# A change to a kernel

A Trainium2 kernel in raw Bass. Each change is traced through the code before it is run; then its result is given, and at the end why.

## The inputs

From the reference program:

~~~python
D_MODEL = 1024
BATCH = 1
SEQ = 1024
DEPTH = 1
D_PLE = 256
CONV_WIDTH = 4
NORM_EPS = 1e-6
RG_WIDTH = D_MODEL // 2
RG_BLOCKS = 8
RG_BLOCK = RG_WIDTH // RG_BLOCKS
RG_C = 8.0
GDN_HEADS = 8
GDN_DK = 128
GDN_DV = 128
GDN_KEY = GDN_HEADS * GDN_DK
GDN_VAL = GDN_HEADS * GDN_DV
GDN_CHUNK = 64
S5_WIDTH = D_MODEL // 2
S5_GROUP = 16
S5_GROUPS = S5_WIDTH // S5_GROUP
S5_STATE = 64
D_MIX = RG_WIDTH + GDN_VAL + S5_WIDTH
N_IN = 2 * RG_WIDTH + 2 * GDN_KEY + 2 * GDN_VAL + 2 * GDN_HEADS + 2 * S5_WIDTH
_first_inputs = first_inputs
_narrow_inputs = first_inputs
DEPTH_2 = 2
GRID_W = 64
CTX_LEN = 256
EPS = 1e-6
LSTM_HEADS = 4
LSTM_DIM = 128
LSTM_WIDTH = LSTM_HEADS * LSTM_DIM
LSTM_CONV = 5
LSTM_CHUNK = 128
ATTN_HEADS = 8
ATTN_KV_HEADS = 2
ATTN_GROUP = ATTN_HEADS // ATTN_KV_HEADS
ATTN_DIM = 64
ATTN_WINDOW = 128
ATTN_BLOCK = 128
ROPE_BASE = 10000.0
AB_IN = sum(AB_SPLITS)
AB_OFFSETS = tuple(sum(AB_SPLITS[:i + 1]) for i in range(len(AB_SPLITS) - 1))
def setup_inputs(seed=0):
    out = dict(first_inputs(seed))
    for name, value in second_inputs(seed + 1).items():
        if name != "x":
            out[name + "_2"] = value
    return out
def setup_inputs(seed=0):
    import zlib
    import numpy as np
    out = dict(_drawn_inputs(seed))
    spreads = {}
    factors = {'norm_mix_g_2': 4.158,
     'norm_ffn_g_2': 3.122,
     'ab_conv_w_2': 7.857,
     'ab_head_g_2': 8.0,
     'gm_ln_g_2': 3.088,
     'gm_ln_b_2': 3.931,
     'gm_b_s_2': 3.008}
    for name, (base, spread) in spreads.items():
        noise = np.random.default_rng([zlib.crc32(name.encode()), seed]).standard_normal(out[name].shape)
        drawn = base * np.exp(spread * noise) if base else spread * noise
        out[name] = jnp.asarray(drawn.astype(out[name].dtype))
    for name, factor in factors.items():
        out[name] = (out[name] * factor).astype(out[name].dtype)
    return out
~~~

## The kernel

This version passes the check below. Parts that the changes do not touch are left out, as marked.

~~~python
from contextlib import ExitStack
import numpy as np
import concourse.bass as bass
from concourse import mybir
F32 = mybir.dt.float32
I32 = mybir.dt.int32
U32 = mybir.dt.uint32
ALU = mybir.AluOpType
ACT = mybir.ActivationFunctionType
AX = mybir.AxisListType
P = 128
SEQ = 1024
D = 1024
NT = SEQ // P
KD = D // P
BANK = 512
EPS = 1e-6
RG_W, GDN_W, S5_W = 512, 1024, 512
HEADS = 8
# ... lines 20 to 23 left out
        self.eng, self.sem, self.n, self.off = eng, sem, 0, 0
# ... lines 25 to 40 left out
class Stage:
    def __init__(self, nc, name):
        self.nc, self.name, self.ctx, self.sems = nc, name, ExitStack(), []
    def sb(self, name, shape, dt=F32):
        return self.ctx.enter_context(self.nc.sbuf_tensor(f"{self.name}_{name}", shape, dt))
    def sem(self, name):
        self.sems.append(self.nc.alloc_semaphore(f"{self.name}_{name}"))
        return self.sems[-1]
# ... lines 49 to 51 left out
    def block(self):
        self.ctx.callback(self.clear)
        return self.ctx.enter_context(self.nc.Block())
# ... lines 55 to 62 left out
        s_g = st.sem("gains")
        block = st.block()
        @block.gpsimd
        def _(eng):
            step = Steps(eng, s_fill)
            for t, v in ((C.ident, 0.0), (C.ones, 1.0), (C.up_incl, 1.0), (C.low_incl, 1.0), (C.eps, EPS)):
                step(eng.memset(t[:, :], v))
            step(eng.memset(C.cond[:, :, :], 0.0))
            step = Steps(eng, s_sel)
            sel = eng.affine_select
            step(sel(out=C.ident[:, :], in_=C.ident[:, :], compare_op=ALU.not_equal, fill=1.0, base=0,
                     pattern=[[-1, P]], channel_multiplier=1))
            step(sel(out=C.up_incl[:, :], in_=C.up_incl[:, :], compare_op=ALU.is_ge, fill=0.0, base=0,
                     pattern=[[1, P]], channel_multiplier=-1))
            step(sel(out=C.low_incl[:, :], in_=C.low_incl[:, :], compare_op=ALU.is_ge, fill=0.0, base=0,
                     pattern=[[-1, P]], channel_multiplier=1))
        @block.sync
        def _(eng):
            with nc.allow_non_contiguous_dma(reason="one value per channel"):
                for i, name in enumerate(("norm_g", "ple_norm_g")):
                    eng.dma_start(C.gain[:, i, :], A[name][0].rearrange("(k p) -> p k", p=P)).then_inc(s_g, 16)
            eng.wait_ge(s_g, 32)
def stage_norm(nc, C, name, X, XT, gain, shift, nt=NT, src=None, rows_out=None, keep=None):
    with Stage(nc, name) as st:
        xn = st.sb("xn", [P, 2, D])
        junk = st.sb("junk", [P, D])
# ... lines 89 to 92 left out
        s_ssq, s_rms, s_rstd, s_xn = st.sem("ssq"), st.sem("rms"), st.sem("rstd"), st.sem("xn")
        s_tr, s_evv, s_eva = st.sem("turned"), st.sem("evac_v"), st.sem("evac_a")
        s_rows = [st.sem("rows0"), st.sem("rows1")]
        block = st.block()
        @block.sync
        def _(eng):
            if src is not None:
                for t in range(nt):
                    eng.dma_start(X[:, t, :], src[t * P:(t + 1) * P, :]).then_inc(s_load[t], 16)
            if rows_out is not None:
                for t in range(nt):
                    eng.wait_ge(s_xn, t + 1)
                    eng.dma_start(rows_out[t * P:(t + 1) * P, :], xn[:, t % 2, :]).then_inc(s_rows[t % 2], 16)
                for q in range(2):
                    eng.wait_ge(s_rows[q], 16 * (nt // 2))
# ... lines 108 to 131 left out
            def scale(t):
                eng.wait_ge(s_rms, t + 1)
                eng.reciprocal(rstd[:, t:t + 1], rms[:, t:t + 1]).then_inc(s_rstd, 1)
                eng.wait_ge(s_rstd, t + 1)
                if t >= 2:
                    eng.wait_ge(s_tr, 2 * (t - 1))
                    if rows_out is not None:
                        eng.wait_ge(s_rows[t % 2], 16 * (t // 2))
                eng.tensor_scalar(xn[:, t % 2, :], X[:, t, :], rstd[:, t:t + 1], None, ALU.mult).then_inc(s_xn, 1)
# ... lines 141 to 154 left out
        def _(eng):
            for t in range(nt):
                eng.wait_ge(s_xn, t + 1)
                for half in range(2):
                    if t >= 2:
                        eng.wait_ge((s_evv, s_eva)[half], t - 1)
                    for k in range(KD // 2):
                        ins = eng.transpose(C.ps[2 * (t % 2) + half][:, k * P:(k + 1) * P],
                                            xn[:, t % 2, (half * 4 + k) * P:(half * 4 + k + 1) * P], C.ident[:, :])
                    ins.then_inc(s_tr, 1)
TWO_PI = 6.283185307179586
def stage_in(nc, C, A, S, X, HT):
# ... lines 167 to 185 left out
    L, G, CG, N = 8, 32, 16, 64
    GB, NB, NP = 4, 8, 9
    S5_0, S5_P = 10, 4
    at_s5 = lambda n, off: (n - off - S5_0) // S5_P if n >= S5_0 + off and (n - off - S5_0) % S5_P == 0 and (n - off - S5_0) // S5_P < NB else None
    RT = RG_W // P
# ... lines 191 to 193 left out
    R = NT * HEADS
# ... lines 195 to 203 left out
    with Stage(nc, "pr") as st:
# ... lines 205 to 210 left out
        xn = o[:, 0:2, :]
        junk = sq
# ... lines 213 to 216 left out
        rows = st.sb("rows", [R, 5, P])
# ... lines 218 to 222 left out
        wr, bias, sc8 = st.sb("wr", [P, 2, RT, P]), st.sb("rgb", [P, 2, RT]), st.sb("sc8", [P, 2, RT])
# ... lines 224 to 228 left out
        mult = st.sb("mult", [P, P])
# ... lines 230 to 240 left out
        gl, gr, gs = (M[0:R, i, :, :].rearrange("p i c -> p (i c)") for i in range(3))
# ... lines 242 to 247 left out
        s_x = [st.sem(f"x{t}") for t in range(NT)]
        s_ssq, s_rms, s_rstd, s_xn, s_tr, s_evv, s_eva = (st.sem(s) for s in ("ssq", "rms", "rstd", "xn", "turned", "evac_v", "evac_a"))
# ... lines 250 to 260 left out
        s_par, s_bc, s_c, s_io, s_v, s_a = (st.sem(s) for s in ("par", "b", "c", "iota", "dve", "act"))
# ... lines 262 to 267 left out
        block = st.block()
# ... lines 269 to 273 left out
        def _(eng):
# ... lines 275 to 309 left out
            with nc.allow_non_contiguous_dma(reason="parameters by state and by channel"):
# ... lines 311 to 330 left out
                for x_, name in enumerate(("rg_w_a", "rg_w_x")):
                    for e in range(2):
                        src = A[name][0].rearrange("(t e) i j -> e i t j", e=2)[e]
# ... lines 334 to 340 left out
            for n in range(NS + 1):
# ... lines 342 to 349 left out
                if n == 5:
                    eng.wait_ge(s_abr, 1)
                    for j in range(4):
                        src = abr[32 * j:32 * j + HEADS, :].rearrange("h (t c) -> h t c", c=P)
# ... lines 354 to 412 left out
        def _(eng):
# ... lines 414 to 469 left out
            def c_turn():
                eng.wait_ge(s_c, 64)
                for t in range(4):
                    for i, ps in enumerate((bV, bW)):
                        src = cload[:, t, 2 * i:2 * i + 2, :].rearrange("p a n -> p (a n)")
# ... lines 475 to 550 left out
        def _(eng):
# ... lines 552 to 563 left out
            def evac(n):
# ... lines 565 to 611 left out
            def rg_sig(t):
# ... lines 613 to 616 left out
                for j in range(4):
                    r = ring["rg", t, j]
                    eng.wait_ge(s_mm, r + 1)
                    eng.activation(gates[:, j // 2, (j % 2) * BANK:(j % 2 + 1) * BANK], C.ps[r % NRING][:, :], ACT.Sigmoid,
                                   bias=bias[:, j // 2, t:t + 1]).then_inc(s_ev, 1)
# ... lines 622 to 745 left out
            def scale(t):
                eng.wait_ge(s_rms, t + 1)
                eng.reciprocal(rstd[:, t:t + 1], rms[:, t:t + 1]).then_inc(s_rstd, 1)
                eng.wait_ge(s_rstd, t + 1)
                if t >= 2:
                    eng.wait_ge(s_tr, 2 * (t - 1))
                eng.tensor_scalar(xn[:, t % 2, :], X[:, t, :], rstd[:, t:t + 1], None, ALU.mult).then_inc(s_xn, 1)
# ... lines 753 to 986 left out
def stage_gdn(nc, C, A, S, MIX, X):
    GH, B, NB = 4, 32, 4
    NU = 2 * NT
    HU = NU // 2
    units = [divmod(u, 2) for u in range(NU)]
    with Stage(nc, "gdn") as st:
# ... lines 993 to 1021 left out
        block = st.block()
# ... lines 1023 to 1058 left out
        def _(eng):
# ... lines 1060 to 1099 left out
            def inverse_load(u):
# ... lines 1101 to 1104 left out
                for x, tile in ((1, T), (2, TT)):
                    src = S.d["gblk"][x, s].rearrange("(u h b) (r c) -> u b r h c", h=GH, b=NB, r=B)[lu]
# ... lines 1107 to 1425 left out
def stage_outs(nc, C, A, S, MIX, X, first):
# ... lines 1427 to 1429 left out
    with Stage(nc, "outs") as st:
# ... lines 1431 to 1441 left out
        s_gn, s_par, s_w, s_x, s_gate, s_yr = (st.sem(x) for x in ("gain", "par", "w", "x", "gate", "yrg"))
# ... lines 1443 to 1448 left out
        block = st.block()
# ... lines 1450 to 1564 left out
        def _(eng):
# ... lines 1566 to 1577 left out
            def final(t):
                eng.wait_ge(s_z, ST_)
                eng.wait_ge(s_sig, 2 * t + 2)
                eng.tensor_tensor(sg[:, t % 2, :], sg[:, t % 2, :], z[:, t, :], ALU.mult).then_inc(s_sz, 1)
                eng.wait_ge(s_sz, t + 1)
                eng.tensor_tensor(MIX[:, 12 + t, :], sg[:, t % 2, :], gate[:, t, :], ALU.mult).then_inc(s_f5, 1)
# ... lines 1584 to 1605 left out
    def __init__(self, ctx, nc, S, name, rows, gain_row=None, room=None):
        self.rows = [(j, ps, ks, W) for j, (ps, ks, W) in enumerate(rows) if ks.stop <= self.NK]
        sb = lambda nm, shape: ctx.enter_context(nc.sbuf_tensor(f"{name}_{nm}", shape, F32))
        self.w = sb("firstw", [P, self.NK, BANK])
        self.s_w, self.gain_row, self.gain = S.early.sem(f"{name}_first"), gain_row, None
# ... lines 1611 to 1615 left out
        for _, ps, ks, W in self.rows:
# ... lines 1617 to 1625 left out
    def __init__(self, st, C, A, S, mod, gains, first, both, slots, parts=None):
        self.nc, self.C, self.A, self.S, self.mod, self.gains, self.first, self.both = st.nc, C, A, S, mod, gains, first, both
# ... lines 1628 to 1636 left out
    def rows(self, u):
        return 2 if u < self.both else 1
    def loads(self, eng):
        A, l = self.A, self.layer
# ... lines 1641 to 1682 left out
        ps = self.C.ps[7][:, 0:SHARE * n * 2].rearrange("p (k r) -> p k r", r=2)
# ... lines 1684 to 1700 left out
def stage_gemm(nc, C, A, name, srcs, H, mode, gain_row=None, turned=None, extra=None):
    NC_ = D // BANK
    ns = len(srcs)
    with Stage(nc, name) as st:
# ... lines 1705 to 1708 left out
        gain = st.sb("gain", [P, D]) if gain_row is not None else None
        s_t = st.sem("turnedrows")
        s_sg, s_v, s_ev, s_g = st.sem("sig"), st.sem("dve"), st.sem("evac"), st.sem("gain")
        md = ModColumns(st, C, A, *extra) if extra else None
        nq = 3 if md else 4
        block = st.block()
# ... lines 1715 to 1731 left out
        def _(eng):
            if md:
                md.norm_gains(eng)
# ... lines 1735 to 1754 left out
        def _(eng):
            if mode == "gate":
                for u in range(NC_ * NT):
                    eng.wait_ge(s_mm[0], u + 1)
                    if u >= 2:
                        eng.wait_ge(s_ev, u - 1)
                    eng.activation(tmp[:, u % 2, :], C.ps[(u % nq) * ns][:, :], ACT.Sigmoid).then_inc(s_sg, 1)
# ... lines 1762 to 1790 left out
SEVEN = (
# ... lines 1792 to 1802 left out
def stage_seven(nc, C, A, name, LT, rows, K, H, first, gained=False, room=None, extra=None, norm=None):
    K2, TH, NP = K // 2, NT // 2, len(SEVEN)
    with Stage(nc, name) as st:
# ... lines 1806 to 1808 left out
        gain, early = first.gain, [j for j, _, _, _ in first.rows]
# ... lines 1810 to 1813 left out
        if norm:
            XT, ngain, nshift, rows_out = norm
            pairs = ((C.ps[0], C.ps[1]), (C.ps[2], C.ps[7])) if md else ((C.ps[4], C.ps[5]), (C.ps[6], C.ps[7]))
            xn, junk = (wt[:, 4, :], wt[:, 5, :]), wt[:, 6, :]
            ssq, rms, rstd = (st.sb(x, [P, NT]) for x in ("ssq", "rms", "rstd"))
            s_ssq, s_rms, s_rstd, s_xn, s_tr, s_evv, s_eva = (st.sem(x) for x in ("ssq", "rms", "rstd", "xn", "turned", "evac_v", "evac_a"))
            s_rows = [st.sem("rows0"), st.sem("rows1")]
        bank = lambda p, t: C.ps[(TH * p + t) % nbk][:, :]
        block = st.block()
# ... lines 1823 to 1848 left out
        def _(eng):
            for kh, c in QUARTERS:
                for j, (ps, ks, W) in enumerate(rows):
                    if kh * K2 <= ks.start < (kh + 1) * K2 and not (c == 0 and j in early):
                        eng.dma_start(wt[ps, ks, half(c)], W[:, :, half(c)]).then_inc(s_w[c][j], 16)
            if md:
                md.loads(eng)
                md.store(eng)
            if norm and rows_out is not None:
                for t in range(NT):
                    eng.wait_ge(s_xn, t + 1)
                    eng.dma_start(rows_out[t * P:(t + 1) * P, :], xn[t % 2]).then_inc(s_rows[t % 2], 16)
                for q in range(2):
                    eng.wait_ge(s_rows[q], 16 * (NT // 2))
        @block.gpsimd
        def _(eng):
            if md:
                md.norm_gains(eng)
        @block.scalar
        def _(eng):
# ... lines 1869 to 1876 left out
            def evac(t):
                eng.wait_ge(s_tr, 2 * t + 2)
                for k in range(KD // 2, KD):
                    dst = XT[:, k, t * P:(t + 1) * P]
                    ps = pairs[t % 2][1][:, (k - KD // 2) * P:(k - KD // 2 + 1) * P]
                    if nshift is None:
                        ins = eng.activation(dst, ps, ACT.Copy, scale=ngain[:, k:k + 1])
                    else:
                        ins = eng.activation(dst, ps, ACT.Identity, bias=nshift[:, k:k + 1], scale=ngain[:, k:k + 1])
                ins.then_inc(s_eva, 1)
# ... lines 1887 to 1956 left out
        def _(eng):
# ... lines 1958 to 1994 left out
            def scale(t):
                eng.wait_ge(s_rms, t + 1)
                eng.reciprocal(rstd[:, t:t + 1], rms[:, t:t + 1]).then_inc(s_rstd, 1)
                eng.wait_ge(s_rstd, t + 1)
                if t >= 2:
                    eng.wait_ge(s_tr, 2 * (t - 1))
                    if rows_out is not None:
                        eng.wait_ge(s_rows[t % 2], 16 * (t // 2))
                eng.tensor_scalar(xn[t % 2], H[:, t, :], rstd[:, t:t + 1], None, ALU.mult).then_inc(s_xn, 1)
            def evac(t):
                eng.wait_ge(s_tr, 2 * t + 1)
                for k in range(KD // 2):
                    dst = XT[:, k, t * P:(t + 1) * P]
                    ps = pairs[t % 2][0][:, k * P:(k + 1) * P]
                    if nshift is None:
                        ins = eng.tensor_scalar(dst, ps, ngain[:, k:k + 1], None, ALU.mult)
                    else:
                        ins = eng.tensor_scalar(dst, ps, ngain[:, k:k + 1], nshift[:, k:k + 1], ALU.mult, ALU.add)
                ins.then_inc(s_evv, 1)
# ... lines 2014 to 2035 left out
def stage_rms_rows(nc, C, name, X, gain_row, src=None, dst=None):
    with Stage(nc, name) as st:
        gr = st.sb("gr", [P, D])
        junk = st.sb("junk", [P, D])
        ssq, rms, rstd = st.sb("ssq", [P, NT]), st.sb("rms", [P, NT]), st.sb("rstd", [P, NT])
        s_g, s_ssq, s_rms, s_v, s_x, s_st = (st.sem(x) for x in ("gain", "ssq", "rms", "dve", "x", "store"))
        s_load = [st.sem(f"loaded{t}") for t in range(NT)]
        block = st.block()
        @block.sync
        def _(eng):
            if src is not None:
                for t in range(NT):
                    eng.dma_start(X[:, t, :], src[t * P:(t + 1) * P, :]).then_inc(s_load[t], 16)
            eng.dma_start(gr[:, :], gain_row.partition_broadcast(P)).then_inc(s_g, 16)
            if dst is not None:
                for t in range(NT):
                    eng.wait_ge(s_x, t + 1)
                    eng.dma_start(dst[t * P:(t + 1) * P, :], X[:, t, :]).then_inc(s_st, 16)
                eng.wait_ge(s_st, 16 * NT)
        @block.scalar
        def _(eng):
            for t in range(NT):
                if src is not None:
                    eng.wait_ge(s_load[t], 16)
                eng.activation(junk[:, :], X[:, t, :], ACT.Square, accum_out=ssq[:, t:t + 1]).then_inc(s_ssq, 1)
                eng.wait_ge(s_ssq, t + 1)
                eng.activation(rms[:, t:t + 1], ssq[:, t:t + 1], ACT.Sqrt, bias=C.eps[:, 0:1], scale=1.0 / D).then_inc(s_rms, 1)
        @block.vector
        def _(eng):
            step = Steps(eng, s_v)
            eng.wait_ge(s_g, 16)
            for t in range(NT):
                eng.wait_ge(s_rms, t + 1)
                step(eng.reciprocal(rstd[:, t:t + 1], rms[:, t:t + 1]))
                eng.scalar_tensor_tensor(X[:, t, :], X[:, t, :], rstd[:, t:t + 1], gr[:, :], ALU.mult, ALU.mult).then_inc(s_x, 1)
# ... lines 2071 to 2076 left out
def stage_route(nc, C, name, HT, w_router, idx, gate, ahead):
    E, CAP = w_router.shape[1], 2 * SEQ // w_router.shape[1]
    RND = CAP // 8
    EQ, HP, NJ = 32, 64, NT // 2
    with Stage(nc, name) as st:
# ... lines 2082 to 2094 left out
        block = st.block()
        @block.gpsimd
        def _(eng):
            eng.memset(wr[:, :, :], 0.0).then_inc(s_z, 1)
            eng.memset(aff[:, :, :, :], 0.0).then_inc(s_z, 1)
            eng.memset(back[:, :], 0.0).then_inc(s_z, 1)
            eng.wait_ge(s_z, 3)
            eng.affine_select(out=back[:, :], in_=back[:, :], compare_op=ALU.not_equal, fill=1.0, base=1 - P,
                              pattern=[[1, P]], channel_multiplier=1).then_inc(s_z, 1)
        @block.sync
        def _(eng):
            eng.wait_ge(s_z, 1)
            with nc.allow_non_contiguous_dma(reason="short rows"):
                eng.dma_start(wr[:, :, 0:E], w_router.rearrange("(k p) e -> p k e", p=P)).then_inc(s_w, 16)
            ahead(eng)
        @block.tensor
        def _(eng):
# ... lines 2112 to 2128 left out
            eng.transpose(C.ps[3][:, HP:2 * HP], ixf[:, :], C.ident[0:HP, 0:HP]).then_inc(s_t2, 1)
# ... lines 2130 to 2133 left out
        def _(eng):
            eng.wait_ge(s_d, 1)
            eng.activation(aff[:, :, :, 0:E], aff[:, :, :, 0:E], ACT.Exp).then_inc(s_e, 1)
# ... lines 2137 to 2178 left out
def stage_moe(nc, C, name, X, xrows, xacc, idx, gate, gain, shift, wg, wu, wd, gt_row, wb, s_w):
    E = wg.shape[0]
    HB = BANK
    TURNS = E // 2
    with Stage(nc, name) as st:
# ... lines 2184 to 2193 left out
        s_gc, s_ga, s_xt, s_sc = ([st.sem(f"{x}{q}") for q in two] for x in ("gatecol", "gathered", "turned", "added"))
        s_xv, s_xa, s_g, s_u, s_si, s_h, s_ht, s_hv, s_ha, s_y, s_y0, s_y1 = (st.sem(x) for x in (
            "xTv", "xTa", "gateps", "upps", "silu", "h", "hturned", "hTv", "hTa", "yps", "y0", "y1"))
        s_xs, s_gt = st.sem("xstore"), st.sem("gt")
        block = st.block()
        hbank = (2, 4)
        @block.sync
        def _(eng):
            def expert(i, q):
                e = i * 2 + q
                for b in range(6):
                    eng.wait_ge((s_g, s_u)[b % 2] if b < 4 else s_y, e * 2 - 1 + (b // 2 if b < 4 else b - 4))
# ... lines 2206 to 2212 left out
            eng.dma_start(gtr[:, :], gt_row.partition_broadcast(P)).then_inc(s_gt, 16)
# ... lines 2214 to 2240 left out
        def _(eng):
# ... lines 2242 to 2251 left out
            def expert(i, q, later, last):
# ... lines 2253 to 2255 left out
                for half in range(2):
                    for gu in range(2):
# ... lines 2258 to 2261 left out
                        ins.then_inc((s_g, s_u)[gu], 1)
# ... lines 2263 to 2287 left out
        def _(eng):
            def evac_x(i, q):
                eng.wait_ge(s_xt[q], i + 1)
                for k in range(4, KD):
                    ins = eng.activation(xT[:, k, :], C.ps[1][:, (k - 4) * P:(k - 3) * P], ACT.Identity,
                                         bias=shift[:, k:k + 1], scale=gain[:, k:k + 1])
                ins.then_inc(s_xa, 1)
            def expert(i, q, later, last):
                e = i * 2 + q
                for half in range(2):
                    eng.wait_ge(s_g, e * 2 + half + 1)
# ... lines 2299 to 2350 left out
GM_H = 2048
def stage_gmlp_v(nc, C, A, HT, V, wt):
# ... lines 2353 to 2355 left out
    with Stage(nc, "gmv") as st:
# ... lines 2357 to 2363 left out
        block = st.block()
        half = lambda i: slice(i * BANK, (i + 1) * BANK)
        bank = lambda q, t: C.ps[(TH * q + t) % 8][:, :]
# ... lines 2367 to 2373 left out
        ends = {2: (1, 0), 3: (0, 1), 5: (0, 0), 6: (1, 1)}
        final = [(cg, p) for cg in range(CG) for p in sorted(ends)]
# ... lines 2376 to 2384 left out
        def _(eng):
            W = A["gm_w_in_2"][0]
            for cg in range(CG):
                for kh, c in (QUARTERS if cg == 0 else ((1, 0), (1, 1), (0, 0), (0, 1))):
                    if cg:
                        eng.wait_ge(s_b, K2 * nb[(cg - 1) * NP + last_b[kh, c] + 1])
                    for j in range(K2 // 2):
                        k0 = kh * K2 + 2 * j
                        eng.dma_start(wt[:, k0:k0 + 2, half(c)], W[k0 * P:(k0 + 2) * P, GM_H + cg * D + c * BANK:GM_H + cg * D + (c + 1) * BANK]
                                      .rearrange("(k p) c -> p k c", p=P)).then_inc(s_w[kh][c][j], 16)
# ... lines 2395 to 2424 left out
        def _(eng):
# ... lines 2426 to 2438 left out
            def deviations(th):
                for t in range(th * TH, (th + 1) * TH):
                    eng.wait_ge(s_ag, t + 1)
                    eng.activation(sd[:, t:t + 1], ag[:, t, 1:2], ACT.Sqrt, bias=C.eps[:, 0:1]).then_inc(s_sd, 1)
# ... lines 2443 to 2451 left out
        def _(eng):
# ... lines 2453 to 2491 left out
            def normalise(th):
                for t in range(th * TH, (th + 1) * TH):
                    eng.wait_ge(s_sd, t + 1)
                    eng.reciprocal(rs[:, t:t + 1], sd[:, t:t + 1]).then_inc(s_rs, 1)
# ... lines 2496 to 2513 left out
def stage_gmlp_u(nc, C, name, A, HT, V, UT, wt, part, parts, first, reload=None):
    NU, K2, TC, NP = GM_H // P // parts, KD // 2, BANK // P, len(SEVEN)
    GR = A["gm_w_s_2"].shape[1] // parts
    c0, g0 = part * NU * P, part * GR
    with Stage(nc, name) as st:
# ... lines 2519 to 2526 left out
        s_x = st.sem("x")
        s_a, s_b, s_ch, s_mm, s_put, s_acc, s_gl, s_o = (st.sem(x) for x in (
            "sumsA", "sumsB", "chunk", "products", "put", "added", "gelu", "out"))
        block = st.block()
        half = lambda i: slice(i * BANK, (i + 1) * BANK)
        bank = lambda p, t: C.ps[(TC * p + t) % 8][:, :]
# ... lines 2533 to 2540 left out
        ends = {2: (1, 0), 3: (0, 1), 5: (0, 0), 6: (1, 1)}
# ... lines 2542 to 2549 left out
        def _(eng):
# ... lines 2551 to 2556 left out
            with nc.allow_non_contiguous_dma(reason="one value per channel"):
                eng.dma_start(lg[:, :], A["gm_ln_g_2"][0, c0:c0 + NU * P].rearrange("(t p) -> p t", p=P)).then_inc(s_p, 16)
# ... lines 2559 to 2564 left out
            if reload is not None:
# ... lines 2566 to 2568 left out
                eng.dma_start(X[:, :, :], rows.rearrange("(t p) c -> p t c", p=P)).then_inc(s_x, 16)
                eng.wait_ge(s_x, 16)
        @block.tensor
        def _(eng):
            eng.wait_ge(s_ws, 16 * GR)
            for g in range(GR):
                if g >= 2:
                    eng.wait_ge(s_wc, g - 1)
                eng.transpose(C.ps[4 + g % 2][:, 0:P], ws[g], C.ident[:, :]).then_inc(s_wt, 1)
# ... lines 2578 to 2615 left out
            eng.wait_ge(s_vm, 2 * NU)
            eng.wait_ge(s_ec, NU)
# ... lines 2618 to 2635 left out
        def _(eng):
            for p in range(2):
                for t in range(TC):
                    eng.wait_ge(s_mm, TC * p + t + 1)
                    for th, c, sg in SEVEN[p][2]:
                        eng.activation(u(th, c, t), bank(p, t), ACT.Copy, scale=float(sg)).then_inc(s_put, 1)
            for p in order:
                th, c = ends[p]
                for t in range(TC):
                    eng.wait_ge(s_acc, nacc[p] + len(SEVEN[p][2]) * (t + 1))
                    eng.activation(u(th, c, t), u(th, c, t), ACT.Gelu_apprx_tanh).then_inc(s_gl, 1)
        @block.vector
        def _(eng):
# ... lines 2649 to 2696 left out
            eng.wait_ge(s_vm, 2 * NU)
            eng.wait_ge(s_ex, NU)
# ... lines 2699 to 2711 left out
ML_H, CTX = 4, 256
ALL = CTX + SEQ
NA_ = ALL // P
AT_D = 64
def stage_ab_proj(nc, C, A, HA, S):
# ... lines 2717 to 2720 left out
    GW, GP = 64 + ML_H * NA_, ML_H * NA_
    tiles = [("bk", 0)] + [(kind, i) for kind in ("q", "k", "o", "bq") for i in range(4)]
    NTL = len(tiles)
    NG = CTX // P
    place = lambda d, t: t if d == 0 else (NG - 1 - t if t < NG else NG + NA_ - 1 - t)
    with Stage(nc, "abp") as st:
# ... lines 2727 to 2736 left out
        I, F, ab, e, u, ln, b, a, M, bM = (st.sb(x, [GW, P]) for x in ("i", "f", "abs", "e", "u", "ln", "b", "a", "M", "bM"))
        E, mc, nml = st.sb("ends", [GW, 2]), st.sb("mcol", [GW, 1]), st.sb("nml", [GW, 1])
        Rw, mm = st.sb("endrow", [1, 2, GW]), st.sb("mrow", [1, P])
        Z = st.sb("rows", [GW, 5, P])
# ... lines 2741 to 2749 left out
        block = st.block()
# ... lines 2751 to 2755 left out
        def _(eng):
# ... lines 2757 to 2760 left out
            with nc.allow_non_contiguous_dma(reason="per-channel parameters"):
                load(1, AG, 16, 1, 256)
                eng.dma_start(gb[:, :], A["ab_gate_b_2"][0].partition_broadcast(P)).then_inc(s_par, 16)
# ... lines 2764 to 2787 left out
        def _(eng):
# ... lines 2789 to 2821 left out
            def carries_turn():
                eng.wait_ge(s_gm, 1)
                eng.transpose(C.ps[7][0:GW, 256:257], mm[:, 0:GW], C.ident[0:1, 0:1]).then_inc(s_gm2, 1)
# ... lines 2825 to 2856 left out
        def _(eng):
            def finish(c):
# ... lines 2859 to 2864 left out
                eng.activation(o[:, c % 2, CTX:], cv[:, c % 2, CTX + 4:CTX + 4 + SEQ], ACT.Silu).then_inc(s_o, 1)
# ... lines 2866 to 2925 left out
        def _(eng):
# ... lines 2927 to 2990 left out
            def carries():
                eng.wait_ge(s_gE2, 1)
                step(eng.tensor_copy(Rw[:, :, :].rearrange("p x c -> p (x c)"), C.ps[7][0:1, 0:2 * GW]))
                for d in range(2):
                    for h in range(ML_H):
                        at = 64 * d + h
                        ends = [Rw[:, x, at:at + GP - ML_H + 1:ML_H] for x in range(2)]
# ... lines 2998 to 3030 left out
        def _(eng):
# ... lines 3032 to 3034 left out
            for c in range(12):
# ... lines 3036 to 3043 left out
                else:
                    eng.dma_start(S.d["m" + kind][rows, :], o[:, c % 2, CTX:]).then_inc(s_st[c % 2], 16)
# ... lines 3046 to 3049 left out
def stage_mlstm(nc, C, S, name, steps, fwd_at, bwd_at, Cst, HX, first, og=None, head_gain=None):
    GH = ML_H
    with Stage(nc, name) as st:
# ... lines 3053 to 3064 left out
        s_kT, s_qk, s_kw, s_df, s_DT, s_SD, s_qa, s_nm, s_up, s_h, s_S, s_rt, s_r2 = (sems(x) for x in (
# ... lines 3066 to 3072 left out
        pair = lambda bank: bank[:, 0:2 * (P + 1)].rearrange("p (h c) -> p h c", h=2)
        numer = lambda g, h: a[g][h // 2][:, (h % 2) * (P + 1):(h % 2 + 1) * (P + 1)]
        grown = lambda g, h: (b, c)[h // 2][g][:, (h % 2) * (P + 1):(h % 2 + 1) * (P + 1)]
        block = st.block()
# ... lines 3077 to 3082 left out
        scale = float(P ** -0.5)
        @block.sync
        def _(eng):
            def turn(i, par, later):
                n = i * 2 + par
                k, q, v, bc, col = (t[par] for t in (ks, qs, vs, bcs, cols))
                for g in g2:
# ... lines 3090 to 3099 left out
                    for x in (range(2) if out else (1,)):
                        eng.dma_start(bc[g][:, x, :, :], S.d["mrow"][g, x, bass.ds(step * GH, GH), :].partition_broadcast(P)).then_inc(s_ld[par][g], 16)
                    if out:
                        eng.dma_start(q[g][:, :, :], chan(S.d["mq"])[:, :, bass.ds(t0 - CTX, P)]).then_inc(s_ld[par][g], 16)
# ... lines 3104 to 3164 left out
        def _(eng):
            def turn(i, par, later):
                n = i * 2 + par
                k, q, v, bc, col = (t[par] for t in (ks, qs, vs, bcs, cols))
                for g in g2:
                    eng.wait_ge(s_kT[g], n + 1)
                    for h in range(GH):
                        ins = eng.activation(kw[g][:, h, :], c[g][:, h * P:(h + 1) * P], ACT.Copy, scale=col[g][:, 1, h:h + 1])
                    ins.then_inc(s_kw[g], 1)
                    if out:
                        eng.wait_ge(s_df[g], n + 1)
                        eng.activation(f(DT[g]), f(DT[g]), ACT.Exp, scale=-1.0).then_inc(s_DT[g], 1)
            by_pairs(eng, steps, turn)
        @block.vector
        def _(eng):
# ... lines 3180 to 3187 left out
            def turn(i, par, later):
# ... lines 3189 to 3201 left out
                for g in g2:
                    edge = P - 1 if g == 0 else 0
                    if out:
# ... lines 3205 to 3214 left out
                        eng.reciprocal(rt[g][:, :], rt[g][:, :]).then_inc(s_r2[g], 1)
                        eng.wait_ge(s_r2[g], n + 1)
# ... lines 3217 to 3228 left out
def stage_ml_out(nc, C, S, HX, MB, og, first):
    NB = 4
    with Stage(nc, "mlo") as st:
        hh, sq = st.sb("h", [P, NB, ML_H, P]), st.sb("sq", [P, 2, ML_H, P])
        ss, rt = (st.sb(x, [P, NT, ML_H]) for x in ("ss", "rt"))
        s_h, s_sq, s_rt, s_r, s_n, s_tr, s_f = (st.sem(x) for x in ("h", "square", "root", "recip", "normed", "turned", "final"))
        block = st.block()
        @block.sync
        def _(eng):
            eng.wait_ge(S.s_mod, 64)
            first.load(eng)
        @block.vector
        def _(eng):
            def add(t):
                if t >= NB:
                    eng.wait_ge(s_tr, t - NB + 1)
                    eng.wait_ge(s_sq, ML_H * (t - NB + 1))
                eng.tensor_tensor(hh[:, t % NB], HX[0][:, t], HX[1][:, t], ALU.add).then_inc(s_h, 1)
            def scale(t):
                eng.wait_ge(s_rt, t + 1)
                eng.reciprocal(rt[:, t, :], rt[:, t, :]).then_inc(s_r, 1)
                eng.wait_ge(s_r, t + 1)
                eng.wait_ge(s_h, t + 1)
                eng.tensor_tensor(hh[:, t % NB], hh[:, t % NB], rt[:, t, :].unsqueeze(2).to_broadcast([P, ML_H, P]),
                                  ALU.mult).then_inc(s_n, 1)
            def final(t):
                ts = slice(t * P, (t + 1) * P)
                eng.wait_ge(s_tr, t + 1)
                eng.tensor_tensor(MB[:, 0:ML_H, ts], C.ps[t % 2][:, :].rearrange("p (h c) -> p h c", h=ML_H), og[:, :, ts],
                                  ALU.mult).then_inc(s_f, 1)
# ... lines 3259 to 3261 left out
            for t in range(NT):
                scale(t)
                if t:
                    final(t - 1)
                if t + 3 < NT:
                    add(t + 3)
            final(NT - 1)
        @block.scalar
        def _(eng):
            for t in range(NT):
                eng.wait_ge(s_h, t + 1)
                if t >= 2:
                    eng.wait_ge(s_sq, ML_H * (t - 1))
                for h in range(ML_H):
                    eng.activation(sq[:, t % 2, h, :], hh[:, t % NB, h, :], ACT.Square, accum_out=ss[:, t, h:h + 1]).then_inc(s_sq, 1)
                eng.wait_ge(s_sq, ML_H * (t + 1))
                eng.activation(rt[:, t, :], ss[:, t, :], ACT.Sqrt, bias=C.eps[:, 0:1], scale=1.0 / P).then_inc(s_rt, 1)
        @block.tensor
        def _(eng):
            for t in range(NT):
                eng.wait_ge(s_n, t + 1)
                if t >= 2:
                    eng.wait_ge(s_f, t - 1)
                for h in range(ML_H):
                    ins = eng.transpose(C.ps[t % 2][:, h * P:(h + 1) * P], hh[:, t % NB, h, :], C.ident[:, :])
                ins.then_inc(s_tr, 1)
def stage_attn(nc, C, A, S, MB):
    LOC = 3 * P
    KW = LOC + CTX
    GH = 4
    NPH = GH + 1
    NB = 4
    LAG = 3
    D_ = AT_D
    with Stage(nc, "attn") as st:
# ... lines 3297 to 3301 left out
        s_sk, s_sc, s_el, s_ec, s_m, s_mh, s_rd, s_e, s_v, s_p, s_tr, s_cp, s_pv, s_po = (
            st.sem(x) for x in ("sink", "scores", "evloc", "evctx", "max", "headmax", "recip", "exp", "dve", "p", "turned", "copied", "pv", "out"))
        block = st.block()
        scale = D_ ** -0.5
        def blocks(n):
            return [(i, n - 1 + i) for i in range(3) if 0 <= n - 1 + i < NT]
        def keys(n):
            return [(i, CTX // P + bl) for i, bl in blocks(n)] + [(3, 0), (4, 1)]
# ... lines 3310 to 3314 left out
        def _(eng):
            eng.dma_start(sink[:, :], A["ab_sink_2"][0].partition_broadcast(P)).then_inc(s_sk, 16)
        @block.tensor
        def _(eng):
            def scores(n, x):
# ... lines 3320 to 3327 left out
                qs = slice(n * P, (n + 1) * P)
                at, lo, nb = *blocks(n)[0], len(blocks(n))
                row = [slice(D_ * g, D_ * (g + 1)) for g in range(2)]
# ... lines 3331 to 3343 left out
            def turn(z):
# ... lines 3345 to 3348 left out
                for g in range(2):
# ... lines 3350 to 3352 left out
                    for h in range(GH):
                        ins = eng.transpose(tbank(z, g)[:, h * P:(h + 1) * P], Sc[n % NB][:, g, h, kb * P:(kb + 1) * P], C.ident[:, :])
                    ins.then_inc(s_tr, 1)
            def values(z):
# ... lines 3357 to 3360 left out
                for g in range(2):
                    cs = slice(D_ * g, D_ * (g + 1))
# ... lines 3363 to 3376 left out
        def _(eng):
# ... lines 3378 to 3382 left out
            def local(n, h):
# ... lines 3384 to 3387 left out
                if h == 0:
                    if n >= NB:
                        eng.wait_ge(s_tr, 2 * z_end[n - NB])
# ... lines 3391 to 3409 left out
            def sums(n):
# ... lines 3411 to 3413 left out
                eng.reciprocal(rd[q][:, :], ls[q][:, :]).then_inc(s_rd, 1)
# ... lines 3415 to 3423 left out
        def _(eng):
            for n in range(NT):
                q, lo = n % NB, blocks(n)[0][0] * P
                eng.wait_ge(s_rd, n + 1)
                for g in range(2):
                    for h in range(GH):
                        i = GH * g + h
                        ins = eng.tensor_scalar(Sc[q][:, g, h, lo:], Sc[q][:, g, h, lo:], rd[q][:, i:i + 1], None, ALU.mult)
                ins.then_inc(s_p, 1)
        @block.scalar
        def _(eng):
            def copies(z):
                for g in range(2):
                    eng.wait_ge(s_tr, 2 * z + g + 1)
# ... lines 3438 to 3443 left out
            def exps(n, js):
                q, lo = n % NB, blocks(n)[0][0] * P
                for j in js:
                    if j == 0:
                        eng.wait_ge(s_m, n + 1)
                    row = Sc[q][:, j // GH, j % GH, lo:]
                    eng.activation(row, row, ACT.Exp, bias=nmx[q][:, j:j + 1], accum_out=ls[q][:, j:j + 1])
                if 2 * GH - 1 in js:
                    eng.activation(es[q][:, :], es[q][:, :], ACT.Exp).then_inc(s_e, 1)
            def context(n):
                if n >= NB:
                    eng.wait_ge(s_tr, 2 * z_end[n - NB])
                eng.wait_ge(s_sc, NPH * n + 1)
                for g in range(2):
                    ins = eng.activation(Sc[n % NB][:, g, :, LOC + P:], C.ps[2 * ((NPH * n) % 2) + g][:, :]
                                         .rearrange("p (h c) -> p h c", h=GH), ACT.Copy, scale=scale)
                ins.then_inc(s_ec, 1)
            for n in range(NT + LAG):
                for x in range(NPH):
                    if x == 0 and n < NT:
                        context(n)
                    if x and 1 <= n <= NT:
                        exps(n - 1, (2 * x - 2, 2 * x - 1))
                    z = z_of.get((n - LAG, x))
                    if z is not None:
                        copies(z)
                        if x == 1 and n > LAG:
                            outputs(n - LAG - 1)
            outputs(NT - 1)
def first_block(nc, C, A, S, X, mod, gains, cond):
    with nc.sbuf_tensor("hT1", [P, KD, SEQ], F32) as HT:
        stage_in(nc, C, A, S, X, HT)
    with nc.sbuf_tensor("mix1", [P, (RG_W + GDN_W + S5_W) // P, SEQ], F32) as MIX:
        stage_gdn(nc, C, A, S, MIX, X)
        rows = plain_rows(A["w_out"][0], 16)
        with ExitStack() as ctx:
            first = FirstWeights(ctx, nc, S, "wout", rows)
            stage_outs(nc, C, A, S, MIX, X, first)
            stage_seven(nc, C, A, "wout", MIX, rows, 16, X, first, extra=(S, mod, gains, SHARE, 0, 2),
# ... lines 3483 to 3497 stand in the diff
        rows = plain_rows(W[0:512, :], 4) + [
            (slice(64 * g, 64 * g + 64), slice(4, 8), W[512 + 256 * g:768 + 256 * g, :].rearrange("(t d) c -> d t c", d=AT_D))
            for g in range(2)]
        first = FirstWeights(ctx, nc, S, "abo", rows, S.d["mod"][0, 2 * D:3 * D], room=S.bk)
        with ExitStack() as state:
            Cst = [sb(f"stateC{g}", [P, ML_H, P + 1], state) for g in range(2)]
            HX = [sb(f"hx{g}", [P, NT, ML_H, P], state) for g in range(2)]
            NCX = CTX // P
            stage_mlstm(nc, C, S, "mlc", NCX, lambda n: n * 1, lambda n: n * -1 + (NCX - 1), Cst, None, True)
            stage_mlstm(nc, C, S, "mlx", NT, lambda n: n + NCX, lambda n: n * -1 + (NCX + NT - 1), Cst, HX, False, S.bq, A["ab_head_g_2"][0])
            stage_ml_out(nc, C, S, HX, MB, S.bq, first)
        stage_seven(nc, C, A, "abo", MB, rows, 8, X, first,
                    norm=(MB, gains[:, 0, 1, 0, :], mod[:, 0, 3 * KD:4 * KD, 0], S.d["xrows"]))
def mixer_gmlp(nc, C, A, S, X, UT, mod, gains):
    PARTS = 2
    K = GM_H // P // PARTS
    with nc.sbuf_tensor("hG", [P, KD, SEQ], F32) as HT, nc.sbuf_tensor("vG", [P, NT, GM_H], F32) as V:
        stage_norm(nc, C, "n5", X, HT, gains[:, 1, 0, 0, :], mod[:, 1, 0:KD, 0], src=S.d["xacc"])
        stage_gmlp_v(nc, C, A, HT, V, UT)
        for part in range(PARTS):
            rows = plain_rows(A["gm_w_out_2"][0][part * K * P:(part + 1) * K * P, :], K)
            with ExitStack() as ctx:
                first = FirstWeights(ctx, nc, S, f"gmo{part}", rows, S.d["mod"][1, 2 * D:3 * D])
                stage_gmlp_u(nc, C, f"gmu{part}", A, HT, V, UT, X if part == 0 else V[:, :, 0:D], part, PARTS, first,
                             (X, S.d["xacc"]) if part == 0 else None)
                stage_seven(nc, C, A, f"gmo{part}", UT, rows, K, X, first, room=V[:, :, part * D:(part + 1) * D],
                            norm=(UT, gains[:, 1, 1, 0, :], mod[:, 1, 3 * KD:4 * KD, 0], S.d["xrows"]) if part == PARTS - 1 else None)
def ffn(nc, C, A, S, X, HT, mod, gains, l):
    gain, shift = gains[:, l, 1, 0, :], mod[:, l, 3 * KD:4 * KD, 0]
    E = A["moe_w_router_2"].shape[2]
    W = [A[x][l] for x in ("moe_w_gate_2", "moe_w_up_2", "moe_w_down_2")]
    with nc.sbuf_tensor(f"idx{l}", [P, E], U32) as idx, nc.sbuf_tensor(f"gates{l}", [P, E], F32) as gate, Stage(nc, f"ffn{l}") as st:
        wb = [st.sb(f"w{b}", [P, KD, BANK]) for b in range(AHEAD)]
        s_w = [st.sem(f"w{b}") for b in range(AHEAD)]
        st.ctx.callback(st.clear)
# ... lines 3533 to 3536 left out
        stage_moe(nc, C, f"moe{l}", X, S.d["xrows"], S.d["xacc"], idx, gate, gain, shift, *W, S.d["mod"][l, 5 * D:6 * D], wb, s_w)
def build(nc, A, out):
    C, S = Names(), Names()
    scratch = dict(q=[GDN_W, SEQ], k=[GDN_W, SEQ], v=[GDN_W, SEQ], z=[GDN_W, SEQ], u=[S5_W, SEQ],
                   s5g=[S5_W, SEQ], y5=[S5_W, SEQ], yrg=[RG_W, SEQ], ab=[2, NT, HEADS, P], grow=[3, NT * HEADS, P], gcol=[P, 4 * NT * HEADS], gblk=[3, 2, P, 1024],
                   mod=[2, 6 * D], pT=[256, SEQ], xrows=[SEQ, D], xacc=[SEQ, D], mq=[512, SEQ], mk=[512, ALL], mo=[512, SEQ], mv=[ALL, 512],
                   mrow=[2, 2, ML_H * NA_, P], mcol=[P, 2, 3, ML_H * NA_])
    S.d = {k: nc.dram_tensor(f"scratch_{k}", shape, F32, kind="Internal").ap() for k, shape in scratch.items()}
    with ExitStack() as ctx:
        S.early = ctx.enter_context(Stage(nc, "early"))
        S.early.ctx.callback(S.early.clear)
        S.s_mod = S.early.sem("modstored")
        def sb(name, shape):
            return ctx.enter_context(nc.sbuf_tensor(name, shape, F32))
        C.ident, C.ones, C.up_incl, C.low_incl = (sb(x, [P, P]) for x in ("ident", "ones", "up_incl", "low_incl"))
        C.eps, C.gain = sb("eps", [P, 1]), sb("gain", [P, 2, KD])
        C.ps = [ctx.enter_context(nc.psum_tensor(f"ps{b}", [P, BANK], F32)) for b in range(8)]
        mod, gains = sb("mod", [P, 2, 6 * KD, 2]), sb("gains", [P, 2, 2, 2, KD])
        cond = sb("cond", [P, KD, 2])
        C.cond = cond
        X = sb("X", [P, NT, D])
        stage_consts(nc, C, A)
        first_block(nc, C, A, S, X, mod, gains, cond)
        with nc.sbuf_tensor("hA", [P, KD, ALL], F32) as HA:
            MB = HA[:, :, CTX:]
            mixer_ab(nc, C, A, S, X, HA, MB, mod, gains)
            ffn(nc, C, A, S, X, MB, mod, gains, 0)
        with nc.sbuf_tensor("uT", [P, 8, SEQ], F32) as UT:
            mixer_gmlp(nc, C, A, S, X, UT, mod, gains)
            ffn(nc, C, A, S, X, UT, mod, gains, 1)
        stage_rms_rows(nc, C, "fin2", X, A["final_norm_g_2"], src=S.d["xacc"], dst=out)
# ... lines 3568 to 3576 left out
def kernel(**inputs):
# ... lines 3578 to 3582 left out
    A = {k[3:]: nc.dram_tensor(k, a.shape, mybir.dt.from_np(a.dtype), kind="ExternalInput").ap() for k, a in arrays.items()}
    out = nc.dram_tensor("out_0", (1, SEQ, D), F32, kind="ExternalOutput").ap()
# ... lines 3585 to 3587 left out
~~~

## The check

Each version is built for the chip and then run in the instruction-level simulator with its race detector on. The run must end, and the outputs must be finite and agree with the reference within bounds. A version can fail by a data race, a semaphore race, a deadlock, NaN or inf, wrong values, a read of memory that it has not written, or a refusal by the build. The simulator fills memory that was never written with NaN and refuses most reads of bytes that still belong to an earlier tile. The race detector takes semaphore waits and drains, with what follows from them, as order. Queue order serves between TensorE's matmuls and transposes, except in the row-tile case below; on another engine it does not order a compute instruction's write after an earlier compute instruction's read, whatever the distance. It also counts as data races, when nothing orders them, two engines on one PSUM bank and 32-partition quadrant, reads included; two matmuls from different row tiles of one tiling mode into one bank and quadrant; and two Pool instructions in which different Q7 cores both read or both write the same 16 partitions, the cores being counted from each operand's start partition. A wait on an engine's compute instruction covers its earlier compute instructions. Most reads of SBUF or PSUM bytes last written under another tensor's name are refused, padding included.

## Change 1, to the kernel above

~~~diff
--- before.py
+++ after.py
@@ -3483,15 +3483,112 @@
                         norm=(MIX, C.gain[:, 1, :], None, None))
         with nc.sbuf_tensor("pT", [P, 2, SEQ], F32) as pT:
             stage_gemm(nc, C, A, "ple", [(MIX, plain_rows(A["ple_w_gate"][0], 8), 8), (pT, plain_rows(A["ple_w_proj"][0], 2), 2)], X, "gate", turned=(pT, S.d["pT"]), extra=(S, mod, gains, 0, 4, 8))
-    stage_rms_rows(nc, C, "fin1", X, A["final_norm_g"])
+def stage_ends(nc, C, A, X, HA, gains, mod):
+    NG = CTX // P
+    NU = NG + NT
+    with Stage(nc, "ends") as st:
+        gr, junk = st.sb("gr", [P, D]), st.sb("junk", [P, D])
+        CX, xn = st.sb("ctx", [P, NG, D]), st.sb("xn", [P, 3, D])
+        sq1, rm1, rs1 = (st.sb(x, [P, NT]) for x in ("sq1", "rm1", "rs1"))
+        sq2, rm2, rs2 = (st.sb(x, [P, NU]) for x in ("sq2", "rm2", "rs2"))
+        s_g, s_q1, s_m1, s_r1, s_x, s_q2, s_m2, s_r2, s_xn, s_tr, s_evv, s_eva = (st.sem(x) for x in (
+            "gain", "squares1", "root1", "recip1", "rows", "squares2", "root2", "recip2", "xn", "turned", "evac_v", "evac_a"))
+        s_c = [st.sem(f"ctx{t}") for t in range(NG)]
+        block = st.block()
+        where = lambda n: (1, slice(n * P, (n + 1) * P)) if n < NG else (0, slice(CTX + (n - NG) * P, CTX + (n - NG + 1) * P))
+        rows = lambda n: CX[:, n, :] if n < NG else X[:, n - NG, :]
+        pair = lambda n, i: C.ps[2 * (n % 4) + i]
+        @block.sync
+        def _(eng):
+            for t in range(NG):
+                eng.dma_start(CX[:, t, :], A["ctx_2"][0][t * P:(t + 1) * P, :]).then_inc(s_c[t], 16)
+            eng.dma_start(gr[:, :], A["final_norm_g"].partition_broadcast(P)).then_inc(s_g, 16)
+        @block.scalar
+        def _(eng):
+            def root1(t):
+                eng.activation(junk[:, :], X[:, t, :], ACT.Square, accum_out=sq1[:, t:t + 1]).then_inc(s_q1, 1)
+                eng.wait_ge(s_q1, t + 1)
+                eng.activation(rm1[:, t:t + 1], sq1[:, t:t + 1], ACT.Sqrt, bias=C.eps[:, 0:1], scale=1.0 / D).then_inc(s_m1, 1)
+            def root2(n):
+                if n < NG:
+                    eng.wait_ge(s_c[n], 16)
+                else:
+                    eng.wait_ge(s_x, n - NG + 1)
+                eng.activation(junk[:, :], rows(n), ACT.Square, accum_out=sq2[:, n:n + 1]).then_inc(s_q2, 1)
+                eng.wait_ge(s_q2, n + 1)
+                eng.activation(rm2[:, n:n + 1], sq2[:, n:n + 1], ACT.Sqrt, bias=C.eps[:, 0:1], scale=1.0 / D).then_inc(s_m2, 1)
+            def evac(n):
+                r, ts = where(n)
+                eng.wait_ge(s_tr, 2 * n + 2)
+                for k in range(5, KD):
+                    ins = eng.activation(HA[:, k, ts], pair(n, 1)[:, (k - 4) * P:(k - 3) * P], ACT.Identity,
+                                         bias=mod[:, 0, k:k + 1, r], scale=gains[:, 0, 0, r, k:k + 1])
+                ins.then_inc(s_eva, 1)
+            root1(0)
+            root1(1)
+            for t in range(NG):
+                root2(t)
+            for t in range(NT):
+                if t + 2 < NT:
+                    root1(t + 2)
+                root2(NG + t)
+                if t >= 1:
+                    evac(t - 1)
+            for n in range(NT - 1, NU):
+                evac(n)
+        @block.vector
+        def _(eng):
+            def final(t):
+                eng.wait_ge(s_m1, t + 1)
+                eng.reciprocal(rs1[:, t:t + 1], rm1[:, t:t + 1]).then_inc(s_r1, 1)
+                eng.wait_ge(s_r1, t + 1)
+                eng.scalar_tensor_tensor(X[:, t, :], X[:, t, :], rs1[:, t:t + 1], gr[:, :], ALU.mult, ALU.mult).then_inc(s_x, 1)
+            def scale(n):
+                eng.wait_ge(s_m2, n + 1)
+                eng.reciprocal(rs2[:, n:n + 1], rm2[:, n:n + 1]).then_inc(s_r2, 1)
+                eng.wait_ge(s_r2, n + 1)
+                if n >= 3:
+                    eng.wait_ge(s_tr, 2 * (n - 2))
+                if n >= NG:
+                    eng.wait_ge(s_x, n - NG + 1)
+                eng.tensor_scalar(xn[:, n % 3, :], rows(n), rs2[:, n:n + 1], None, ALU.mult).then_inc(s_xn, 1)
+            def evac(n):
+                r, ts = where(n)
+                eng.wait_ge(s_tr, 2 * n + 2)
+                for k in range(5):
+                    ins = eng.tensor_scalar(HA[:, k, ts], pair(n, k // 4)[:, (k % 4) * P:(k % 4 + 1) * P], gains[:, 0, 0, r, k:k + 1],
+                                            mod[:, 0, k:k + 1, r], ALU.mult, ALU.add)
+                ins.then_inc(s_evv, 1)
+            eng.wait_ge(s_g, 16)
+            final(0)
+            final(1)
+            for n in range(NG):
+                scale(n)
+            for t in range(NT):
+                if t + 2 < NT:
+                    final(t + 2)
+                if t >= 1:
+                    evac(t - 1)
+                scale(NG + t)
+            for n in range(NT - 1, NU):
+                evac(n)
+        @block.tensor
+        def _(eng):
+            for n in range(NU):
+                eng.wait_ge(s_xn, n + 1)
+                if n >= 4:
+                    eng.wait_ge(s_evv, n - 3)
+                    eng.wait_ge(s_eva, n - 3)
+                for i in range(2):
+                    for k in range(KD // 2):
+                        ins = eng.transpose(pair(n, i)[:, k * P:(k + 1) * P], xn[:, n % 3, (i * 4 + k) * P:(i * 4 + k + 1) * P], C.ident[:, :])
+                    ins.then_inc(s_tr, 1)
 def mixer_ab(nc, C, A, S, X, HA, MB, mod, gains):
     with ExitStack() as ctx:
         def sb(name, shape, c=ctx):
             return c.enter_context(nc.sbuf_tensor(name, shape, F32))
         S.bq, S.bk, S.kc, S.bv = sb("bq", [P, 4, SEQ]), sb("bk", [P, SEQ]), sb("kc", [P, CTX]), sb("bv", [P, NA_, P])
-        stage_norm(nc, C, "n3", X, HA[:, :, CTX:], gains[:, 0, 0, 0, :], mod[:, 0, 0:KD, 0])
-        with nc.sbuf_tensor("ctx", [P, CTX // P, D], F32) as CX:
-            stage_norm(nc, C, "n3c", CX, HA[:, :, 0:CTX], gains[:, 0, 0, 1, :], mod[:, 0, 0:KD, 1], nt=CTX // P, src=A["ctx_2"][0])
+        stage_ends(nc, C, A, X, HA, gains, mod)
         stage_ab_proj(nc, C, A, HA, S)
         stage_attn(nc, C, A, S, MB)
         W = A["ab_w_out_2"][0]
~~~

### Trace

1. Hunk inventory.
- Removed from `first_block`: `stage_rms_rows(nc, C, "fin1", X, ...)`.
- Removed from `mixer_ab`: `stage_norm` "n3" (X into `HA[:, :, CTX:]`), the `ctx` tensor, and "n3c" (context into `HA[:, :, 0:CTX]`).
- Added: `stage_ends`, one block with sync, scalar, vector and tensor programs. It uses SBUF `gr`, `junk`, `CX`, `xn` (3 slots), six statistics tiles, twelve semaphores plus `s_c[0..1]`, and all eight PSUM banks through `pair(n, i) = C.ps[2 * (n % 4) + i]`.
- Constants: NG = 2, NT = 8, NU = 10. Units 0 and 1 are context, units 2 to 9 are X rows.

2. Space and names. The stage's own tiles are `gr` 4 KiB, `junk` 4 KiB, `CX` 8 KiB, `xn` 12 KiB, and small columns. Around them stand X at 32 KiB, `HA` at 8·1280·4 = 40 KiB, and bq, bk, kc, bv at 16 + 4 + 1 + 5 KiB. That is about 126 KiB plus constants, far below 208 KiB. `CX` is written by DMA before use, `gr` is covered by `eng.wait_ge(s_g, 16)`, and X was written in `first_block`.

3. Operands. `mod` is [P, 2, 48, 2], so `mod[:, 0, k:k+1, r]` is [P, 1]. `gains` is [P, 2, 2, 2, 8], so `gains[:, 0, 0, r, k:k+1]` is [P, 1] as well. Row r = 1 goes to the context and r = 0 to X, matching the removed calls. `where(0)` gives columns 0:128, `where(2)` gives 256:384 and `where(9)` gives 1152:1280. All of `HA` is covered once.

4. Statistics chain. `root1(t)` squares X[t] into `junk`, waits `s_q1 >= t+1`, then takes the root into `s_m1`. `final(t)` waits `s_m1 >= t+1`, so its in-place write of X[t] follows the square's read. `root2(2+t)` waits `s_x >= t+1`, so it reads finished rows. Could two writes of `junk` meet? Each Square is followed by a wait on its own count before the next Square, so they are ordered. `scale` reads X after `eng.wait_ge(s_x, n - NG + 1)`. For context units, `s_m2 >= n+1` implies the square, which itself waited on `s_c[n]`.

5. Do the programs stall?
- Scalar runs root1(0), root1(1), root2(0), root2(1), then for t=0: root1(2), and root2(2) needing `s_x >= 1`.
- Vector runs final(0), final(1), scale(0), scale(1), then final(2) needing `s_m1 >= 3`. Scalar supplies that before root2(2).
- At t=1, vector does final(3), evac(0) needing `s_tr >= 2` (unit 0 was transposed after scale(0)), then scale(3) needing `s_tr >= 2`.
- Middle trip t=4: final(6), evac(3) needing `s_tr >= 8`, scale(6) needing `s_tr >= 8`. Units 0 to 3 give 8, and tensor unit 3 needs only `s_xn >= 4`.
- Tensor unit 4 needs `s_evv >= 1` and `s_eva >= 1`, and unit 9 needs 6 of each. At the last trip, t=7, evac(6) precedes scale(9), so both counts reach 7.
- The tail evacuates 7, 8 and 9. No cycle appears.

6. Slot reuse. `xn[:, n % 3, :]` at n=3 overwrites unit 0, and `s_tr >= 2` covers both of its transpose groups. At n=9 the wait is 14, which covers unit 6. Bank reuse at n=4 takes banks 0 and 1 from unit 0, and the waits on both evacuations cover it.

7. Who reads which bank during evacuation? The split is 5 and 3, while a bank holds 4 blocks.
- Vector: `for k in range(5)` with `pair(n, k // 4)[:, (k % 4) * P:...]`. For k=0..3 this is bank `pair(n, 0)`. For k=4, `k // 4` is 1, so it reads `pair(n, 1)[:, 0:128]`.
- Scalar: `for k in range(5, KD)` with `pair(n, 1)[:, (k - 4) * P:...]`, that is `pair(n, 1)` columns 128:512.
- For unit 0, both engines read `C.ps[1]` on all 128 partitions. For unit 6 it is `C.ps[5]`, and for unit 9 `C.ps[3]`.

The columns are disjoint and the values come out right. The Trainium skill's PSUM page, though, counts any two different engines on one bank and quadrant as a collision, reads against reads and disjoint columns included.

8. Does anything order those two reads? Vector's evac(n) waits only `s_tr >= 2n+2`, and scalar's evac(n) waits the same count. Scalar never waits on `s_evv` and vector never waits on `s_eva`. Other links at n=0:
- Scalar reaches evac(0) after root2(3), which needs `s_x >= 2` from final(1), an instruction before vector's evac(0).
- Vector reaches evac(0) after final(3), which needs `s_m1 >= 4` from root1(3), an instruction before scalar's evac(0).

So neither read follows the other. The tail is plainer still: for n = 7, 8, 9 both engines run evac after evac with only the common `s_tr` threshold. For units 0 to 5, tensor waits for both four units later, which does not order the two reads against each other. The pair is unordered in every unit.

9. Remaining places. The removed stage boundaries had ordered the final norm, the X norm and the context norm. In the merged block `s_x` orders the final norm before the X norm, and `s_g` and `s_c` cover the gain and context DMAs, each found above. The transposes write units n+1 to n+3 into other banks while unit n is read, so tensor against the readers is clean. Each semaphore has one producing engine or one DMA, and its thresholds rise monotonically.

10. Weighing. Data flow, slots, space and progress hold. The one fault is the fifth block of each unit: vector reads `pair(n, 1)` while scalar may be reading it, first at unit 0 in `C.ps[1]`. No wait separates them on any schedule, so the race detector is expected to report a PSUM bank conflict in `stage_ends` before any output is compared.

Verdict before the run: it fails with a data race (chance of passing: 3 in 100).

### Result

The version failed with a data race.

~~~text
PsumBankConflict: PSUM bank conflict (core 0): DVE READ(ps1) and the earlier Activation READ(ps1) both use PSUM bank 1, partitions 0-31, and nothing orders them: the earlier instruction is Activation instruction #715 and engine DVE is only synchronized with Activation instructions through #710.
Prior Instruction I-9368 : ACT Activation out=[dt.float32@hA_set+8960:[[10240, 128], [1, 128]]] in=[dt.float32@ps1_set+384:[[512, 128], [1, 128]], dt.float32@mod_set+15:[[192, 128], [2, 1]], dt.float32@gains_set+15:[[64, 128], [1, 1]], 0] func=ActivationFunctionType.Identity  update:S[ends_evac_a]++1
Current Instruction I-9478 : DVE TensorScalarPtr out=[dt.float32@hA_set+5120:[[10240, 128], [1, 128]]] in=[dt.float32@ps1_set:[[512, 128], [1, 128]], dt.float32@gains_set+12:[[64, 128], [1, 1]], dt.float32@mod_set+9:[[192, 128], [2, 1]]] op0=AluOpType.mult reverse0=False op1=AluOpType.add reverse1=False apply_transpose=False is_tensor_scalar_addr=False is_scalar_tensor_tensor=False is_tensor_tensor_scan=False negate_second_output=False  update:S[ends_evac_v]++1
~~~

## Trying a fix

Steps 7 and 8 found this. The offsets `hA_set+8960` and `hA_set+5120` are blocks 7 (scalar) and 4 (vector) of unit 0, both read from `ps1`. Each engine needs a bank of its own, so the split must be 4 and 4; ordering would serialise them.

~~~diff
--- before.py
+++ after.py
@@ -3521,5 +3521,5 @@
                 r, ts = where(n)
                 eng.wait_ge(s_tr, 2 * n + 2)
-                for k in range(5, KD):
+                for k in range(4, KD):
                     ins = eng.activation(HA[:, k, ts], pair(n, 1)[:, (k - 4) * P:(k - 3) * P], ACT.Identity,
                                          bias=mod[:, 0, k:k + 1, r], scale=gains[:, 0, 0, r, k:k + 1])
@@ -3556,5 +3556,5 @@
                 r, ts = where(n)
                 eng.wait_ge(s_tr, 2 * n + 2)
-                for k in range(5):
+                for k in range(4):
                     ins = eng.tensor_scalar(HA[:, k, ts], pair(n, k // 4)[:, (k % 4) * P:(k % 4 + 1) * P], gains[:, 0, 0, r, k:k + 1],
                                             mod[:, 0, k:k + 1, r], ALU.mult, ALU.add)
~~~

Vector now reads only `pair(n, 0)` and scalar only `pair(n, 1)`, so no unit shares a bank between readers. Blocks 0 to 3 and 4 to 7 still cover `HA` once, and each evacuation still gives one increment, so no threshold moves. Tensor's waits on both counts still guard bank reuse. The remaining risk is a second fault that the first one hid, in the stage or after it; the recounted waits show none. Chance of passing: 93 in 100.

The patched version passed the check.

The pass confirms the cure: `range(4)` leaves `pair(n, 0)` to vector and `range(4, KD)` leaves `pair(n, 1)` to scalar, without an added wait. It gives up the 5 and 3 split and keeps the merged stage. The split did not have to be 4 and 4: a wait that orders the two engines' reads of the shared bank would also meet the rule. Vector's wait at `2 * n + 2` still covers the second transpose group, which vector no longer reads. The two hunks were tested together, and the patched version was not run on a chip.

## Why change 1 failed

The deciding rule is in the message and in the Trainium skill's PSUM page: two engines may not use one bank and quadrant at once, reads included. The removed calls of `stage_norm` put each half of a tile in its own bank and waited `(s_evv, s_eva)[half]` before refilling it. By that page, overlapping reads on a chip raise `PSUM_COLLISION` and mostly return wrong data, so the clause of step 7 that the values come out right holds for the indexing only. The failing version was not run on a chip.

The trace in hindsight. The prediction before the run was right. Step 7 decided it by mapping each block index to its bank, and step 8 by finding that the shared `s_tr` threshold orders neither read. The result met the fault first in unit 0, as step 10 expected.

The pass of the patched version bears out, for the simulator, what steps 2 to 6 say of space, operands, progress and slots, since only the two block ranges changed and every wait stayed as it was.

To carry over. When a change moves the split of PSUM evacuation between VectorE and ScalarE, map each block index to its bank: if the boundary falls inside a bank, both engines touch that bank and, where they share a 32-partition quadrant, need an order between them, even for reads of disjoint columns.
